# Dense-expert schedule: every hidden chunk computed before the output phase, with a deeper activation spill, re-spaced gate spreading and gathered-row pacing, and output stores moved to one queue

A Trainium2 kernel in raw Bass, reviewed for correctness before it was run.

## The reference

~~~python
import math
import jax, jax.numpy as jnp
from jax import lax
import numpy as np
D_MODEL = 1024
BATCH = 1
SEQ = 512
DEPTH = 1
CHUNK = 64
ATTN_HEADS = 8
ATTN_KV_HEADS = 2
ATTN_GROUP = ATTN_HEADS // ATTN_KV_HEADS
HEAD_DIM = D_MODEL // 16
WINDOW = 128
WINDOW_CHUNKS = WINDOW // CHUNK
ROPE_THETA = 500000.0
ROT_DIM = HEAD_DIM // 4
ATTN_SCALE = 1.0 / math.sqrt(HEAD_DIM)
HGRN_HEADS = 4
HGRN_DK = 128
HGRN_DV = (D_MODEL // 2) // HGRN_HEADS
HGRN_CHUNK = CHUNK
ATTN_Q_W = ATTN_HEADS * HEAD_DIM
ATTN_KV_W = ATTN_KV_HEADS * HEAD_DIM
HGRN_K_W = HGRN_HEADS * HGRN_DK
HGRN_V_W = HGRN_HEADS * HGRN_DV
SPLITS = (ATTN_Q_W, ATTN_KV_W, ATTN_KV_W, HGRN_K_W, HGRN_K_W, HGRN_V_W, HGRN_V_W, D_MODEL, D_MODEL)
IN_WIDTH = sum(SPLITS)
PEER_HEADS = 8
PEER_NKEYS = 128
PEER_EXPERTS = PEER_NKEYS * PEER_NKEYS
PEER_QDIM = 256
PEER_HALF = PEER_QDIM // 2
PEER_TOPK = 16
PEER_BLOCK = 128
ALPHA = (2 * DEPTH) ** 0.25
BETA = (8 * DEPTH) ** -0.25
LN_EPS = 1e-5
RMS_EPS = 1e-6
NEG_INF = -1e30
kernel_name = "hybrid_swa_hgrn2_peer_deepnorm"
def layer_norm(x, g, b):
    xf = x.astype(jnp.float32)
    mu = jnp.mean(xf, axis=-1, keepdims=True)
    var = jnp.mean(jnp.square(xf - mu), axis=-1, keepdims=True)
    y = (xf - mu) * lax.rsqrt(var + LN_EPS)
    return (y * g.astype(jnp.float32) + b.astype(jnp.float32)).astype(x.dtype)
def partial_rotary(t, positions):
    half = ROT_DIM // 2
    inv_freq = ROPE_THETA ** (-jnp.arange(0, ROT_DIM, 2, dtype=jnp.float32) / ROT_DIM)
    ang = positions.astype(jnp.float32)[..., None] * inv_freq
    cos = jnp.cos(ang)[:, :, None, :]
    sin = jnp.sin(ang)[:, :, None, :]
    tr = t[..., :ROT_DIM].astype(jnp.float32)
    t1, t2 = tr[..., :half], tr[..., half:]
    rot = jnp.concatenate([t1 * cos - t2 * sin, t2 * cos + t1 * sin], axis=-1).astype(t.dtype)
    return jnp.concatenate([rot, t[..., ROT_DIM:]], axis=-1)
def shift_chunks(t, j):
    if j == 0:
        return t
    pad = ((0, 0), (j, 0)) + ((0, 0),) * (t.ndim - 2)
    return jnp.pad(t[:, :-j], pad)
def sliding_window_gqa_sinks(q, k, v, sinks, positions):
    B, S, _ = q.shape
    nC = S // CHUNK
    q = partial_rotary(q.reshape(B, S, ATTN_HEADS, HEAD_DIM), positions)
    k = partial_rotary(k.reshape(B, S, ATTN_KV_HEADS, HEAD_DIM), positions)
    qc = q.reshape(B, nC, CHUNK, ATTN_KV_HEADS, ATTN_GROUP, HEAD_DIM)
    kc = k.reshape(B, nC, CHUNK, ATTN_KV_HEADS, HEAD_DIM)
    vc = v.reshape(B, nC, CHUNK, ATTN_KV_HEADS, HEAD_DIM)
    kb = jnp.concatenate([shift_chunks(kc, j) for j in reversed(range(WINDOW_CHUNKS))], axis=2)
    vb = jnp.concatenate([shift_chunks(vc, j) for j in reversed(range(WINDOW_CHUNKS))], axis=2)
    s = jnp.einsum('bcqhgd,bckhd->bchgqk', qc, kb).astype(jnp.float32) * ATTN_SCALE
    slot_shift = WINDOW_CHUNKS - 1 - jnp.arange(WINDOW_CHUNKS * CHUNK) // CHUNK
    valid = jnp.arange(nC)[:, None] >= slot_shift[None, :]
    s = jnp.where(valid[None, :, None, None, None, :], s, NEG_INF)
    sink = sinks.astype(jnp.float32).reshape(ATTN_KV_HEADS, ATTN_GROUP)[None, None, :, :, None, None]
    m = jnp.maximum(jnp.max(s, axis=-1, keepdims=True), sink)
    p = jnp.exp(s - m)
    w = p / (jnp.sum(p, axis=-1, keepdims=True) + jnp.exp(sink - m))
    o = jnp.einsum('bchgqk,bckhd->bcqhgd', w.astype(vb.dtype), vb)
    return o.reshape(B, S, ATTN_Q_W)
def hgrn2(q, f_logit, i, gate, lb, norm_g):
    B, S, _ = q.shape
    L = HGRN_CHUNK
    nC = S // L
    f32 = jnp.float32
    qh = jax.nn.silu(q.astype(f32)).reshape(B, nC, L, HGRN_HEADS, HGRN_DK)
    lbr = lb.reshape(HGRN_HEADS, HGRN_DK)
    fg = lbr + (1.0 - lbr) * jax.nn.sigmoid(f_logit.astype(f32).reshape(B, nC, L, HGRN_HEADS, HGRN_DK))
    kh = 1.0 - fg
    bcum = jnp.cumsum(jnp.log(fg), axis=2)
    vh = i.astype(f32).reshape(B, nC, L, HGRN_HEADS, HGRN_DV)
    q_ = qh * jnp.exp(bcum)
    k_ = kh * jnp.exp(-bcum)
    A = jnp.einsum('bclhk,bcshk->bchls', q_, k_)
    A = jnp.where(jnp.tril(jnp.ones((L, L), dtype=bool)), A, 0.0)
    o_intra = jnp.einsum('bchls,bcshv->bclhv', A, vh)
    b_last = bcum[:, :, -1]
    k_end = kh * jnp.exp(b_last[:, :, None] - bcum)
    kv = jnp.einsum('bcshk,bcshv->bchkv', k_end, vh)
    decay = jnp.exp(b_last)
    def step(state, inp):
        d, kvc = inp
        return d[..., None] * state + kvc, state
    init = jnp.zeros((B, HGRN_HEADS, HGRN_DK, HGRN_DV), f32)
    _, s_prev = lax.scan(step, init, (jnp.moveaxis(decay, 1, 0), jnp.moveaxis(kv, 1, 0)))
    s_prev = jnp.moveaxis(s_prev, 0, 1)
    o = o_intra + jnp.einsum('bclhk,bchkv->bclhv', q_, s_prev)
    o = o.reshape(B, S, HGRN_HEADS, HGRN_DV)
    o = o * lax.rsqrt(jnp.mean(jnp.square(o), axis=-1, keepdims=True) + RMS_EPS) * norm_g.astype(f32)
    o = o * jax.nn.silu(gate.astype(f32).reshape(B, S, HGRN_HEADS, HGRN_DV))
    return o.reshape(B, S, HGRN_V_W).astype(q.dtype)
def peer_ffn(x, wq, keys, u, v):
    B, S, D = x.shape
    T = B * S
    xb = x.reshape(T // PEER_BLOCK, PEER_BLOCK, D)
    f32 = jnp.float32
    def block(xt):
        q = (xt @ wq).reshape(PEER_BLOCK, PEER_HEADS, 2, PEER_HALF).astype(f32)
        s1 = jnp.einsum('thd,kd->thk', q[:, :, 0], keys[0].astype(f32))
        s2 = jnp.einsum('thd,kd->thk', q[:, :, 1], keys[1].astype(f32))
        v1, i1 = lax.top_k(s1, PEER_TOPK)
        v2, i2 = lax.top_k(s2, PEER_TOPK)
        cand = (v1[..., :, None] + v2[..., None, :]).reshape(PEER_BLOCK, PEER_HEADS, PEER_TOPK * PEER_TOPK)
        sc, ci = lax.top_k(cand, PEER_TOPK)
        e = (jnp.take_along_axis(i1, ci // PEER_TOPK, axis=-1) * PEER_NKEYS
             + jnp.take_along_axis(i2, ci % PEER_TOPK, axis=-1))
        g = jax.nn.softmax(sc, axis=-1)
        hid = jnp.einsum('thkd,td->thk', u[e], xt)
        act = jax.nn.gelu(hid.astype(f32), approximate=False)
        out = jnp.einsum('thk,thkd->td', (g * act).astype(v.dtype), v[e])
        return out.astype(xt.dtype)
    return lax.map(block, xb).reshape(B, S, D)
def setup_inputs(seed: int = 0) -> dict:
    key = jax.random.key(seed)
    ks = jax.random.split(key, 20)
    nrm = jax.random.normal
    x = nrm(ks[0], (BATCH, SEQ, D_MODEL), jnp.float32)
    positions = (jax.random.randint(ks[1], (BATCH, 1), 0, 65536, dtype=jnp.int32)
                 + jnp.arange(SEQ, dtype=jnp.int32)[None, :])
    col_scales = (1.0, 1.0, BETA, 1.0, 1.0, BETA, 1.0, 1.0, 1.0)
    col_scale = jnp.concatenate([jnp.full((w,), s, jnp.float32) for w, s in zip(SPLITS, col_scales)])
    w_in = nrm(ks[2], (DEPTH, D_MODEL, IN_WIDTH), jnp.float32) * D_MODEL ** -0.5 * col_scale
    attn_sinks = 0.5 * nrm(ks[3], (DEPTH, ATTN_HEADS), jnp.float32)
    hgrn_lb = 0.1 * nrm(ks[4], (DEPTH + 1, HGRN_K_W), jnp.float32)
    hgrn_norm_g = 1.0 + 0.02 * nrm(ks[5], (DEPTH, HGRN_DV), jnp.float32)
    w_proj_attn = nrm(ks[6], (DEPTH, ATTN_Q_W, D_MODEL), jnp.float32) * ATTN_Q_W ** -0.5 * BETA
    w_proj_hgrn = nrm(ks[7], (DEPTH, HGRN_V_W, D_MODEL), jnp.float32) * HGRN_V_W ** -0.5 * BETA
    w_out = nrm(ks[8], (DEPTH, D_MODEL, D_MODEL), jnp.float32) * D_MODEL ** -0.5 * BETA
    ln1_g = 1.0 + 0.02 * nrm(ks[9], (DEPTH, D_MODEL), jnp.float32)
    ln1_b = 0.02 * nrm(ks[10], (DEPTH, D_MODEL), jnp.float32)
    peer_wq = nrm(ks[11], (DEPTH, D_MODEL, PEER_HEADS * PEER_QDIM), jnp.float32) * D_MODEL ** -0.5
    peer_keys = nrm(ks[12], (DEPTH, 2, PEER_NKEYS, PEER_HALF), jnp.float32) * PEER_HALF ** -0.5
    peer_u = nrm(ks[13], (DEPTH, PEER_EXPERTS, D_MODEL), jnp.float32) * D_MODEL ** -0.5
    peer_v = nrm(ks[14], (DEPTH, PEER_EXPERTS, D_MODEL), jnp.float32) * BETA
    ln2_g = 1.0 + 0.02 * nrm(ks[15], (DEPTH, D_MODEL), jnp.float32)
    ln2_b = 0.02 * nrm(ks[16], (DEPTH, D_MODEL), jnp.float32)
    return {"x": x, "positions": positions, "w_in": w_in, "attn_sinks": attn_sinks,
            "hgrn_lb": hgrn_lb, "hgrn_norm_g": hgrn_norm_g, "w_proj_attn": w_proj_attn,
            "w_proj_hgrn": w_proj_hgrn, "w_out": w_out, "ln1_g": ln1_g, "ln1_b": ln1_b,
            "peer_wq": peer_wq, "peer_keys": peer_keys, "peer_u": peer_u, "peer_v": peer_v,
            "ln2_g": ln2_g, "ln2_b": ln2_b}
def reference(x, positions, w_in, attn_sinks, hgrn_lb, hgrn_norm_g, w_proj_attn, w_proj_hgrn,
              w_out, ln1_g, ln1_b, peer_wq, peer_keys, peer_u, peer_v, ln2_g, ln2_b):
    split_points = []
    acc = 0
    for w in SPLITS[:-1]:
        acc += w
        split_points.append(acc)
    lb_all = jnp.cumsum(jax.nn.softmax(hgrn_lb.astype(jnp.float32), axis=0), axis=0)
    for l in range(DEPTH):
        proj = jnp.einsum('bsd,de->bse', x, w_in[l])
        aq, ak, av, hq, hf, hi, hg, ga, gh = jnp.split(proj, split_points, axis=-1)
        attn = sliding_window_gqa_sinks(aq, ak, av, attn_sinks[l], positions)
        rec = hgrn2(hq, hf, hi, hg, lb_all[l], hgrn_norm_g[l])
        mixed = (jax.nn.sigmoid(ga) * (attn @ w_proj_attn[l])
                 + jax.nn.sigmoid(gh) * (rec @ w_proj_hgrn[l]))
        x = layer_norm(ALPHA * x + mixed @ w_out[l], ln1_g[l], ln1_b[l])
        ffn = peer_ffn(x, peer_wq[l], peer_keys[l], peer_u[l], peer_v[l])
        x = layer_norm(ALPHA * x + ffn, ln2_g[l], ln2_b[l])
    return x
_drawn_inputs = setup_inputs
def setup_inputs(seed=0):
    import zlib
    import numpy as np
    out = dict(_drawn_inputs(seed))
    spreads = {}
    factors = {'attn_sinks': 24.554, 'hgrn_lb': 6.108, 'hgrn_norm_g': 4.515, 'ln2_g': 8.19, 'ln2_b': 8.18}
    for name, (base, spread) in spreads.items():
        noise = np.random.default_rng([zlib.crc32(name.encode()), seed]).standard_normal(out[name].shape)
        drawn = base * np.exp(spread * noise) if base else spread * noise
        out[name] = __import__('jax').numpy.asarray(drawn.astype(out[name].dtype))
    for name, factor in factors.items():
        out[name] = (out[name] * factor).astype(out[name].dtype)
    return out
~~~

## The kernel before

This version passed the check below.

Parts that the change does not touch are left out, as marked.

~~~python
import math
from contextlib import ExitStack
import concourse.bass as bass
from concourse import mybir
P = 128
F32 = mybir.dt.float32
U32 = mybir.dt.uint32
I32 = mybir.dt.int32
ALU = mybir.AluOpType
ACT = mybir.ActivationFunctionType
AX_X = mybir.AxisListType.X
S, D = 512, 1024
T = S // P
KC = D // P
CH = 64
NC = S // CH
HEADS, KVH, HD = 8, 2, 64
PAIRS = HEADS // 2
ROT = HD // 4
HALF = ROT // 2
HH, DK, DV = 4, 128, 128
TOKW = HEADS * HD + 2 * KVH * HD + 2 * HH * DV
# ... lines 23 to 26 left out
PH, NK, TOPK = 8, 128, 16
NE = PH * TOPK
HIGH = TOPK // 2
CAND = HIGH * TOPK + HIGH
SCALE = 1.0 / math.sqrt(HD)
NEG = -1e30
LOWEST = -3.0e38
ALPHA = 2.0 ** 0.25
LN_EPS = 1e-5
RMS_EPS = 1e-6
RING, ITEMW = 3, 2048
TW = 256
N_HQF, N_TOK, N_MIX, N_OUT, N_WQ = 4, TOKW // TW, 3 * KC // 2, D // TW, PH
TOK_EARLY = 5
I_TOK = N_HQF
I_MIX = I_TOK + N_TOK
I_OUT = I_MIX + N_MIX
I_WQ = I_OUT + N_OUT
ITEMS = I_WQ + N_WQ
KEPT = N_HQF
RINGED = ITEMS - KEPT
SLOTS = 12
GATHERED = (0, 1)
DENSE = (2, 3)
ND = len(DENSE) * P
EXPERTS = NK
RINGED_ACT = 32
BATCH = 8
SPILL = 64
FIRST = SPILL + RINGED_ACT
UBUFS, VBUFS = 4, 6
LAST = 4
GROUP = 32
GROUPS = ND // GROUP
QUAD = 4
QUADS = ND // QUAD
GBLK = 8
EXP1_AT = 24
EXP_AT = 49
TURN_AT = 51
SPREAD_AT, SPREAD_END = 52, 82
ROOT0_Q = 44
GELU1_AT = FIRST + 12
PAIR = 2
EARLY_ROWS, PAIR_ROWS, HALF_ROWS = 204, 7, 8
HOT_ROWS = 30
MID_ROWS = 314
ACT_BACK_LEAD = 12
AT_CUM, AT_SOFT, AT_HGRN, AT_SOFT2, AT_CAUSAL, AT_STATE, AT_REC, AT_MIX, PAIR_STEP = 44, 50, 52, 56, 64, 68, 76, 90, 16
ODD_STEP, AT_OUT, OUT_STEP, HGRN_STEP, STATE_STEP = 5, 152, 9, 3, 2
ROUTE_ROWS = 6
FG_HEAD, ROPE_HEAD = 4, 6
ROUTE_STEPS = 17
GELU_M = 5
ROPE, SOFT_ARG, V_ZERO, KQ = 1, 2, 3, 4
def rows_at(i):
    return min(4 * NE, MID_ROWS + int(3.2 * min(i, EXPERTS - FIRST)) + int(1.15 * max(0, i - EXPERTS + FIRST)))
NORM1_W = min(i for i in range(EXPERTS) if rows_at(i) == 4 * NE)
def quads_by(c):
    return min(QUADS, max(0, (c - SPREAD_AT + 1) * QUADS // (SPREAD_END - SPREAD_AT)))
def at_mix(m):
    return AT_MIX + PAIR_STEP * (m // 2) + ODD_STEP * (m % 2)
assert at_mix(GELU_M) <= NE < at_mix(GELU_M + 1)
PI2_A = 6.28125
PI2_B = math.floor((2 * math.pi - PI2_A) * 2 ** 19) / 2 ** 19
PI2_C = 2 * math.pi - PI2_A - PI2_B
MAGIC = 1.5 * 2 ** 23
class Front:
    def __init__(self, name, t0, nt, item0, sem):
        self.name, self.t0, self.nt, self.item0 = name, t0, nt, item0
        self.n, self.nc = nt * P, 2 * nt
        self.xT_in = sem(f"{name}_xT_in")
        self.x_in = sem(f"{name}_x_in")
        self.proj_done = sem(f"{name}_proj_done")
        self.proj_out = sem(f"{name}_proj_out")
        self.reached = sem(f"{name}_reached")
        self.qk_turned = sem(f"{name}_qk_turned")
        self.qk_out = sem(f"{name}_qk_out")
        self.score_done = sem(f"{name}_score_done")
        self.score_out = sem(f"{name}_score_out")
        self.soft_exp = sem(f"{name}_soft_exp")
        self.soft_den = sem(f"{name}_soft_den")
        self.soft_done = sem(f"{name}_soft_done")
        self.w_turned = sem(f"{name}_w_turned")
# ... lines 111 to 145 left out
def build(nc, x, xT, w_items, keysT, pos, inv_freq, sinks, lb_logits, norm_g,
          ln1, ln2, ident_d, causal_d, chunk_d, iota_d, u_rows, v_rows, u_cols, v_cols, gates_d, act_d, out):
    with ExitStack() as ctx:
        def sb(name, shape, dt=F32):
            return ctx.enter_context(nc.sbuf_tensor(name, shape, dt))
        def sem(name):
            return ctx.enter_context(nc.semaphore(name))
        KB = 256
        arena = sb("arena", [P, 198 * KB])
        def view(kb, *dims, parts=P, dt=F32):
            n = 1
            for d in dims:
                n *= d
            a = arena[0:parts, int(kb * KB):int(kb * KB) + n]
            if dt != F32:
                a = a.bitcast(dt)
            if len(dims) == 1:
                return a
            names = "abcd"[:len(dims)]
            return a.rearrange(f"p ({' '.join(names)}) -> p {' '.join(names)}",
                               **{k: d for k, d in zip(names[1:], dims[1:])})
        rows = view(0, SLOTS, D)
        u_buf = view(48, UBUFS, KC, P)
        ring = view(64, RING, ITEMW)
        v_buf = [view(kb, D) for kb in (140, 144, 64, 68, 72, 76)]
        x1 = view(88, T, D)
        ln_gb = view(182, 2, D)
        acc = [view(190, D), x1[:, 0, :]]
        eidx = view(194, len(GATHERED), NE, dt=U32)
        gate_w = view(195, len(DENSE), PH, TOPK)
        gexp = view(196.125, PH, TOPK)
        hid = view(196.625, NE)
        wv = view(197.125, NE)
        gsum = view(197.75, PH)
        act_batch = [view(kb, BATCH, ND) for kb in (116, 124, 132, 80)]
        act_ring = [act_batch[k // BATCH][:, k % BATCH, :] for k in range(RINGED_ACT)]
        stage = [view(148, EXPERTS, GROUP), view(64, EXPERTS, GROUP)]
        g_buf = [view(148 + 8 * k, GROUPS, GBLK, GROUP) for k in range(2)]
        hot = view(164, 2, 2 * QUAD, NK)
# ... lines 185 to 188 left out
        sci = view(179.5, PH, TOPK, dt=U32)
        half_i = view(177, 2, NE, dt=U32)
        half_f = view(180, 2, NE)
        half_t = view(177, NE)
        e12 = view(181, 2, NE)
        cand = view(172, PH // 2, CAND)
        onehot = view(164, 2, NE // 2, TOPK)
        kept = [view(kb, ITEMW) for kb in (116, 124, 132, 167)]
        cand0, onehot0 = view(164, 1, CAND), view(165, 2, TOPK, TOPK)
# ... lines 198 to 224 left out
        bank = ctx.enter_context(nc.psum_tensor("bank", [P, 8, 512], F32))
# ... lines 226 to 228 left out
        A = Front("a", 0, 1, 0, sem)
        B = Front("b", 1, T - 1, RINGED, sem)
# ... lines 231 to 239 left out
        gexp_arg = sem("gexp_arg")
        gexp_done = sem("gexp_done")
        landed = [sem(f"landed{i}") for i in range(SLOTS // 2)]
        row_used = sem("row_used")
        hid_ready = sem("hid_ready")
        gelu_done = sem("gelu_done")
        gate_arg = sem("gate_arg")
        gate_exp = sem("gate_exp")
        pick_ready = sem("pick_ready")
        pick_turned = sem("pick_turned")
        pick_out = sem("pick_out")
        hot_ready = sem("hot_ready")
        g_done = sem("g_done")
        g_out = sem("g_out")
        g_stored = [sem(f"g_stored{i}") for i in range(2)]
        g_in = [sem(f"g_in{i}") for i in range(2)]
        u_in = [sem(f"u_in{i}") for i in range(UBUFS)]
        v_in = [sem(f"v_in{i}") for i in range(VBUFS)]
        h_done = sem("h_done")
        act_done = sem("act_done")
        spilled = [sem(f"spilled{k}") for k in range(2)]
        act_back = [sem(f"act_back{k}") for k in range(2)]
        w_ready = sem("w_ready")
        o_done = sem("o_done")
        var2_ready = sem("var2_ready")
        std2_ready = sem("std2_ready")
        y2_ready = sem("y2_ready")
        out_done = [sem(f"out_done{k}") for k in range(2)]
        A.tok = view(0, 1, TOKW)
        A.HQ, A.HF, A.KH = (view(7 + 2 * k, HH, A.n) for k in range(3))
        A.SQ, A.BC = view(13, 2, A.n), view(14, 2, A.n)
        A.rot = view(15, 4, 1, HEADS + KVH, HALF)
        A.qT = view(17, A.nc, HEADS, CH, parts=HD)
        A.SC = view(21, A.nc, PAIRS, P)
        A.PT = view(25, A.nc, PAIRS, P)
        A.attnT, A.recT = view(29, PAIRS, A.n), view(31, HH, A.n)
        A.kendT, A.AT, A.otok = view(33, 1, HH, DK), view(35, 1, HH, P), view(37, 1, HH, DV)
        A.ST = [view(39, HH, DV), view(41, HH, DV), state_in[:, :, :]]
        A.mixT = view(43, KC, A.n)
        A.sig = view(47, 2, 2, A.n)
        A.osq = view(49, HH, DV)
        A.act_in = view(190, KC, A.n)
        A.qTp = view(140, 2 * PH, A.n)
        A.s12 = view(156, 1, 2 * PH * NK)
        B.HQ, B.HF = view(92, HH, B.n), view(98, HH, B.n)
        B.act_in = view(104, KC, B.n)
        B.tok = view(116, B.nt, TOKW)
        B.qTp = view(116, 2 * PH, B.n)
        B.rot = view(140, 4, B.nt, HEADS + KVH, HALF)
        B.qT = view(140, B.nc, HEADS, CH, parts=HD)
        B.PT = view(140, B.nc, PAIRS, P)
        B.SC = view(152, B.nc, PAIRS, P)
        B.attnT = view(164, PAIRS, B.n)
        B.KH = view(170, HH, B.n)
        B.SQ, B.BC = view(176, 2, B.n), view(179, 2, B.n)
# ... lines 295 to 302 left out
        for F in (A, B):
            F.mx, F.snk, F.den = (mxb[:, k, 2 * F.t0:2 * F.t0 + F.nc, :] for k in range(3))
            F.decay = decayb[:, :, 2 * F.t0:2 * F.t0 + F.nc]
            F.rms = rmsb[:, F.t0:F.t0 + F.nt, :]
            F.x1 = x1[:, F.t0:F.t0 + F.nt, :]
            F.kT = F.tok[0:HD, :, K0 - KVH * P:K0].rearrange("p t (g k) -> p t g k", g=KVH)
            F.v_even, F.v_odd = F.tok[:, :, 0:KVH * HD], F.tok[:, :, KVH * HD:2 * KVH * HD]
        CONSTS = 11
        def chunk(i):
            return (SPILL + i) % EXPERTS
        def act_slot(i):
            return act_ring[(SPILL + i) % RINGED_ACT]
        def batch_spilled(eng, b):
            eng.wait_ge(spilled[b % 2], 16 * (b // 2 + 1))
        def out_units(F):
            return ([(k, t) for k in range(N_OUT - 2) for t in range(F.nt)]
                    + [(k, t) for t in range(F.nt) for k in range(N_OUT - 2, N_OUT)])
        def item(F, k):
            return kept[k] if k < KEPT else ring[:, (F.item0 + k - KEPT) % RING, :]
        def item_in(eng, F, k):
            if k < KEPT:
                eng.wait_ge(kept_in[k], 16)
            else:
                n = F.item0 + k - KEPT
                eng.wait_ge(w_in[n % RING], 16 * (n // RING + 1))
        def item_used(eng, F, k):
# ... lines 329 to 332 left out
            elif k < I_OUT:
                pair, part = (k - I_MIX) // 3, (k - I_MIX) % 3
                if part < 2:
                    eng.wait_ge(F.gate_done, 2 * pair + part + 1)
                else:
                    eng.wait_ge(F.mix_done, 2 * pair + 2)
            elif k < I_WQ:
                eng.wait_ge(F.y_done, out_units(F).index((k - I_OUT, F.nt - 1)) + 1)
            else:
                eng.wait_ge(F.pq_done, 2 * (k - I_WQ + 1))
        class Chain:
            def __init__(self, eng):
                self.eng, self.n = eng, 0
            def __call__(self, ins):
                ins.then_inc(step, 1)
                self.n += 1
                return ins
            def wait(self):
                self.eng.wait_ge(step, self.n)
# ... lines 352 to 356 left out
        def _(sp):
            def load(F, k):
                if k < KEPT:
                    sp.dma_start(item(F, k), w_items[k]).then_inc(kept_in[k], 16)
                    return
                n = F.item0 + k - KEPT
                if n >= RING:
                    old = n - RING
                    item_used(sp, *((A, old + KEPT) if old < RINGED else (B, old - RINGED + KEPT)))
                sp.dma_start(item(F, k), w_items[k]).then_inc(w_in[n % RING], 16)
            def load_xT(F):
                sp.dma_start(F.act_in, xT.rearrange("(c p) t -> p c t", p=P)[:, :, F.t0 * P:(F.t0 + F.nt) * P]
                             ).then_inc(F.xT_in, 16)
            def load_x(F):
                sp.dma_start(F.x1, x.rearrange("(t p) d -> p t d", p=P)[:, F.t0:F.t0 + F.nt, :]).then_inc(F.x_in, 16)
            load_xT(A)
            load(A, 0)
# ... lines 374 to 397 left out
            def load_u(c):
                if c >= UBUFS:
                    sp.wait_ge(h_done, c - UBUFS + 1)
                sp.dma_start(u_buf[:, c % UBUFS, :, :], u_cols[c].rearrange("p (k e) -> p k e", k=KC)
                             ).then_inc(u_in[c % UBUFS], 16)
            def load_v(i):
                if i >= VBUFS:
                    sp.wait_ge(o_done, i - VBUFS + 1)
                sp.dma_start(v_buf[i % VBUFS], v_cols[chunk(i)]).then_inc(v_in[i % VBUFS], 16)
            def load_gates(b):
                if b >= 2:
                    sp.wait_ge(w_ready, GBLK * (b - 1))
                src = gates_d.rearrange("g p (b n) -> b p g n", b=EXPERTS // GBLK)
                sp.dma_start(g_buf[b % 2].rearrange("p g c t -> p g (c t)"), src[chunk(b * GBLK) // GBLK]
                             ).then_inc(g_in[b % 2], 16)
            def spill(b):
                sp.wait_ge(act_done, BATCH * (b + 1))
                if b >= 2:
                    batch_spilled(sp, b - 2)
                sp.dma_start(act_d[b], act_batch[b % len(act_batch)].rearrange("p c t -> p (c t)")
                             ).then_inc(spilled[b % 2], 16)
            def load_act(b):
                first = EXPERTS - SPILL + BATCH * b
                sp.wait_ge(o_done, first + BATCH - RINGED_ACT)
                if b >= 2:
                    sp.wait_ge(w_ready, first - BATCH)
                sp.dma_start(act_batch[(SPILL + first) // BATCH % len(act_batch)].rearrange("p c t -> p (c t)"), act_d[b]
                             ).then_inc(act_back[b % 2], 16)
            sp.wait_ge(B.pq_done, 2 * PH)
            for c in range(FIRST + UBUFS):
                load_u(c)
                b, late = divmod(c - BATCH - UBUFS, BATCH)
                if late == 0 and 0 <= b < SPILL // BATCH:
                    spill(b)
            sp.wait_ge(idx_ready, 2 * PH)
            for i in range(2):
                load_v(i)
            for k in range(2):
                sp.wait_ge(g_stored[k], 16 * (GROUPS // 2))
            load_gates(0)
            for i in range(2, VBUFS):
                load_v(i)
            load_gates(1)
            for k in range(2):
                batch_spilled(sp, SPILL // BATCH - 2 + k)
            for i in range(EXPERTS):
                if i + VBUFS < EXPERTS:
                    load_v(i + VBUFS)
                if FIRST + UBUFS + i < EXPERTS:
                    load_u(FIRST + UBUFS + i)
                if i % GBLK == GBLK // 2 and i // GBLK + 2 < EXPERTS // GBLK:
                    load_gates(i // GBLK + 2)
                b, late = divmod(i - (EXPERTS - SPILL - ACT_BACK_LEAD), BATCH)
                if late == 0 and 0 <= b < SPILL // BATCH:
                    load_act(b)
            for n, t in enumerate(DENSE):
                sp.wait_ge(y2_ready, len(GATHERED) + n + 1)
                sp.dma_start(out[t * P:(t + 1) * P, :], x1[:, t, :]).then_inc(out_done[1], 16)
            for k in range(2):
                sp.wait_ge(out_done[k], 32)
        @block.tensor
        def _(pe):
            mm = nc.tensor.matmul
            turn = nc.tensor.transpose
            def front(F, other=None):
                n, nt = F.n, F.nt
                pe.wait_ge(F.xT_in, 16)
                if other is not None:
                    pe.wait_ge(other.pq_out, 2 * PH)
                for b in range(2 * N_HQF):
                    item_in(pe, F, b // 2)
                    w = item(F, b // 2).rearrange("p (c n) -> p c n", c=KC)
                    if b >= 4:
                        pe.wait_ge(F.proj_out, b - 3)
                    for c in range(KC):
                        last = mm(bank[:, b % 4, 0:n], w[:, c, b % 2 * P:(b % 2 + 1) * P], F.act_in[:, c, :],
                                  start=c == 0, stop=c == KC - 1)
                    last.then_inc(F.proj_done, 1)
                def project_tok(k):
                    item_in(pe, F, I_TOK + k)
                    w = item(F, I_TOK + k).rearrange("p (c n) -> p c n", c=KC)
                    for t in range(nt):
                        b = 2 * N_HQF + k * nt + t
                        pe.wait_ge(F.proj_out, b - 3)
                        for c in range(KC):
                            last = mm(bank[:, b % 4, 0:TW], F.act_in[:, c, t * P:(t + 1) * P], w[:, c, :],
                                      start=c == 0, stop=c == KC - 1)
# ... lines 485 to 491 left out
                for t in range(nt):
                    for part in range(3):
                        u = 3 * t + part
                        if u >= 4:
                            pe.wait_ge(F.qk_out, u - 3)
                        for k in range(4 if part < 2 else 2):
                            h = 4 * part + k
                            last = turn(bank[0:HD, 4 + u % 4, k * P:(k + 1) * P],
# ... lines 500 to 502 left out
                for c in range(F.nc):
                    if c >= 4:
                        pe.wait_ge(F.score_out, c - 3)
                    for j in range(PAIRS):
# ... lines 507 to 509 left out
                        if c % 2:
                            last = mm(o, q, F.kT[:, c // 2, g, :], start=True, stop=True)
                        else:
                            last = mm(o[:, 0:CH], q, F.kT[:, c // 2, g, 0:CH], start=True, stop=True)
                            if c or F.t0:
                                before = F.kT[:, c // 2 - 1, g, CH:P] if c else k_last[:, g, :]
                                last = mm(o[:, CH:P], q, before, start=True, stop=True)
                    last.then_inc(F.score_done, 1)
# ... lines 518 to 526 left out
                def times_v(c):
# ... lines 528 to 530 left out
                    for j in range(PAIRS):
# ... lines 532 to 534 left out
                        for hh in range(2):
                            o = bank[hh * HD:(hh + 1) * HD, 6 + c % 2, j * CH:(j + 1) * CH]
                            p = F.PT[:, c, j, hh * CH:(hh + 1) * CH]
                            if c % 2:
                                last = mm(o, F.tok[:, c // 2, vc], p, start=True, stop=True)
                            else:
                                first = c == 0 and F.t0 == 0
                                last = mm(o, F.v_even[:, c // 2, vz], p, start=True, stop=first)
                                if not first:
                                    before = F.v_odd[:, c // 2 - 1, vz] if c else v_last[:, vz]
                                    last = mm(o, before, p, start=False, stop=True)
                    last.then_inc(F.av_done, 1)
# ... lines 547 to 554 left out
                for t in range(nt):
# ... lines 556 to 566 left out
                    last.then_inc(F.at_done, 1)
                states = F.nc if F.t0 == 0 else F.nc - 1
                def chunk_kv(c):
                    if c >= states:
                        return
                    t, cc = c // 2, c % 2
                    pe.wait_ge(F.kend_out, t + 1)
# ... lines 574 to 689 left out
            def hidden(c):
                pe.wait_ge(u_in[c % UBUFS], 16 * (c // UBUFS + 1))
                if c >= 2:
                    pe.wait_ge(act_done, c - 1)
# ... lines 694 to 731 left out
            for c in range(FIRST):
# ... lines 733 to 735 left out
                if c == SPREAD_AT:
                    pe.wait_ge(pick_out, 2 * len(DENSE))
                hidden(c)
                for q in range(quads_by(c - 1), quads_by(c)):
# ... lines 740 to 746 left out
        def _(act):
            fn = nc.scalar.activation
            def front(F):
# ... lines 750 to 754 left out
                def copy_tok(k):
                    for t in range(nt):
                        b = 2 * N_HQF + k * nt + t
                        act.wait_ge(F.proj_done, b + 1)
                        fn(F.tok[:, t, k * TW:(k + 1) * TW], bank[:, b % 4, 0:TW],
                           ACT.Copy if k * TW < G0 else ACT.Silu).then_inc(F.proj_out, 1)
                if F is A:
                    act.wait_ge(setup_arg, 1)
# ... lines 763 to 785 left out
                for c in range(F.nc):
                    act.wait_ge(F.score_done, c + 1)
                    w = CH if c == 0 and F is A else P
                    fn(F.SC[:, c, :, 0:w], bank[:, 4 + c % 4, :].rearrange("p (j k) -> p j k", j=PAIRS)[:, :, 0:w],
                       ACT.Copy, scale=SCALE).then_inc(F.score_out, 1)
# ... lines 791 to 863 left out
                for h in range(PH):
# ... lines 865 to 867 left out
                    if h != 1:
                        copy_scores(max(h - 1, 0))
                copy_scores(PH - 1)
            front(A)
            front(B)
            def gelu(c):
                act.wait_ge(h_done, c + 1)
                if c >= FIRST:
                    act.wait_ge(o_done, c - FIRST + 1)
                elif c >= RINGED_ACT and c % BATCH == 0:
                    batch_spilled(act, (c - RINGED_ACT) // BATCH)
# ... lines 879 to 891 left out
                fn(stage[g % 2][:, :, k * QUAD:(k + 1) * QUAD].rearrange("p e t -> p t e"),
                   bank[:, 6 + q % 2, :].rearrange("p (t e) -> p t e", t=QUAD), ACT.Copy).then_inc(g_out, 1)
                if k == GROUP // QUAD - 1:
                    act.wait_ge(g_out, q + 1)
                    nc.scalar.dma_start(gates_d[g], stage[g % 2].rearrange("p e t -> p (e t)")).then_inc(g_stored[g % 2], 16)
            def root(n):
                act.wait_ge(var2_ready, n + 1)
                fn(rstd[:, :], rstd[:, :], ACT.Sqrt).then_inc(std2_ready, 1)
            def hid_gelu(n):
                act.wait_ge(hid_ready, n + 2)
                part = hid[:, n * (NE // 2):(n + 1) * (NE // 2)]
                fn(part, part, ACT.Gelu).then_inc(gelu_done, 1)
            for c in range(FIRST):
                if c == EXP1_AT:
                    act.wait_ge(gexp_arg, 2)
                    fn(gexp, gexp, ACT.Exp).then_inc(gexp_done, 1)
                if c == EXP_AT:
                    gate_exps(0)
                    gate_exps(1)
                if c == TURN_AT:
                    copy_picks(0)
                    copy_picks(1)
                gelu(c)
                for q in range(quads_by(c - 1), quads_by(c)):
                    copy_gates(q)
                    if q == ROOT0_Q:
                        root(0)
            for c in range(FIRST, EXPERTS):
                gelu(c)
                if c == GELU1_AT:
                    hid_gelu(0)
            hid_gelu(1)
            for n in range(1, T):
                root(n)
        @block.vector
        def _(dve):
            v = nc.vector
            ch = Chain(dve)
            def steps(*ins, fill=None):
                for x in ins:
                    ch(x())
                if fill:
                    fill()
                ch.wait()
            dve.wait_ge(consts_in, 16 * CONSTS)
            steps(lambda: v.tensor_tensor(lbm[:, :], lbl[:, 0, :], lbl[:, 1, :], ALU.max),
                  lambda: v.tensor_copy(pos_f[:, :], pos_i[:, :]),
                  lambda: v.memset(v_last[0:CH, :], 0.0))
            v.tensor_tensor(lbl[:, :, :], lbl[:, :, :], lbm[:, :].unsqueeze(1).to_broadcast([P, 2, HH]), ALU.subtract).then_inc(setup_arg, 1)
            steps(lambda: v.tensor_tensor(ang[:, :, :], pos_f[:, :].unsqueeze(2).to_broadcast([P, T, HALF]),
                                          freq[:, :].unsqueeze(1).to_broadcast([P, T, HALF]), ALU.mult))
            steps(lambda: v.tensor_scalar(turns[:, :, :], ang[:, :, :], 1.0 / (2 * math.pi), None, ALU.mult))
            steps(lambda: v.tensor_scalar(turns[:, :, :], turns[:, :, :], MAGIC, None, ALU.add))
            steps(lambda: v.tensor_scalar(turns[:, :, :], turns[:, :, :], MAGIC, None, ALU.subtract))
            for part in (PI2_A, PI2_B, PI2_C):
                steps(lambda: v.scalar_tensor_tensor(out=ang[:, :, :], in0=turns[:, :, :], scalar=-part,
                                                     in1=ang[:, :, :], op0=ALU.mult, op1=ALU.add))
            steps(lambda: v.tensor_scalar(trig[:, 1, :, :], ang[:, :, :], 3.1415925, -3.1415925, ALU.min, ALU.max))
            steps(lambda: v.tensor_scalar(trig[:, 0, :, :], trig[:, 1, :, :], -1.0, None, ALU.mult))
            steps(lambda: v.tensor_tensor(trig[:, 0, :, :], trig[:, 0, :, :], trig[:, 1, :, :], ALU.min))
            steps(lambda: v.tensor_scalar(trig[:, 0, :, :], trig[:, 0, :, :], math.pi / 2, None, ALU.add))
            dve.sem_inc(setup_arg, 1)
# ... lines 954 to 958 left out
            def rows_until(q):
                while done[0] < q:
                    r = done[0]
                    s, t, k = r % SLOTS, r // (2 * NE), r % NE
                    if r % (2 * NE) < NE:
                        if t and k == NE // 2:
                            dve.wait_ge(row_used, r)
                            dve.sem_inc(hid_ready, 1)
                        dve.wait_ge(landed[s // 2], 32 * (r // SLOTS + 1))
                        v.tensor_tensor_reduce(rows[:, s, :], rows[:, s, :], x1[:, t, :], 1.0, 0.0,
                                               ALU.mult, ALU.add, hid[:, k:k + 1]).then_inc(row_used, 1)
                    else:
                        if k == 0:
                            dve.wait_ge(row_used, r)
                            dve.sem_inc(hid_ready, 1)
                            dve.wait_ge(gexp_done, t + 1)
                            normalise(gexp)
                            weights(t + 1, slice(0, NE // 2 if t else NE))
                            steps(lambda: v.tensor_scalar(acc[t], x1[:, t, :], ALPHA, None, ALU.mult))
                        if t and k == NE // 2:
                            weights(t + 2, slice(NE // 2, NE))
                        dve.wait_ge(landed[s // 2], 32 * (r // SLOTS + 1))
                        dve.wait_ge(row_used, r)
                        v.scalar_tensor_tensor(out=acc[t], in0=rows[:, s, :], scalar=wv[:, k:k + 1], in1=acc[t],
                                               op0=ALU.mult, op1=ALU.add).then_inc(row_used, 1)
                    done[0] += 1
            done = [0]
            def forget_gates(F):
                dve.wait_ge(F.proj_out, 4 if F is A else 2 * KEPT)
                for h in range(HH):
                    ch(v.tensor_scalar(F.HF[:, h, :], F.HF[:, h, :], omlb[:, h:h + 1], lbv[:, h:h + 1], ALU.mult, ALU.add))
# ... lines 990 to 1007 left out
            def front(F, rows_until):
# ... lines 1009 to 1033 left out
                sink = sinkc[:, :].unsqueeze(1).to_broadcast([P, nch, PAIRS])
                steps(lambda: v.tensor_reduce(F.mx, F.SC, AX_X, ALU.max))
                steps(lambda: v.tensor_tensor(F.mx, F.mx, sink, ALU.max))
                steps(lambda: v.tensor_tensor(F.snk, sink, F.mx, ALU.subtract),
                      lambda: v.tensor_scalar(F.mx, F.mx, -1.0, None, ALU.mult))
# ... lines 1039 to 1223 left out
            def one_hots(d, first):
                dve.wait_ge(pick_out, 2 * (d + 1))
                for q in range(d * QUADS // len(DENSE), (d + 1) * QUADS // len(DENSE)):
                    if q >= 2:
                        dve.wait_ge(g_done, q - 1)
# ... lines 1229 to 1233 left out
                    v.tensor_tensor(out[:, 1, :, :], out[:, 1, :, :],
                                    gT[d][:, ts].unsqueeze(2).to_broadcast([P, QUAD, NK]), ALU.mult).then_inc(hot_ready, 1)
                    rows_until(first + HOT_ROWS * (q + 1) // QUADS)
            def weigh(i):
                if i < EXPERTS - SPILL:
                    dve.wait_ge(act_done, SPILL + i + 1)
                else:
                    b = (i - (EXPERTS - SPILL)) // BATCH
                    dve.wait_ge(act_back[b % 2], 16 * (b // 2 + 1))
                b = i // GBLK
# ... lines 1244 to 1247 left out
            def second_norm(n, y):
                dve.sem_inc(route_gate, 1)
                layer_norm(n, y, y, var2_ready, std2_ready, y2_ready)
            def dense_norm(n, t):
                dve.wait_ge(o_done, EXPERTS - LAST + n + 1)
                for half in range(2):
                    xs = x1[:, t, half * 512:(half + 1) * 512]
                    ch(v.scalar_tensor_tensor(out=xs, in0=xs, scalar=ALPHA, in1=bank[:, 2 * n + half, :],
                                              op0=ALU.mult, op1=ALU.add))
                ch.wait()
                second_norm(len(GATHERED) + n, x1[:, t, :])
            forget_gates(A)
            rotate(A)
# ... lines 1261 to 1284 left out
            for part in range(PH // PAIR):
                route_part(GATHERED[1], part, PH // PAIR, e12, store1, first, PAIR_ROWS)
                first += PAIR_ROWS
            softmax_arg()
            dve.wait_ge(idx_ready, 2 * PH)
            for d, t in enumerate(DENSE):
                for half in range(2):
                    route_part(t, half, 2, e12d[d], None, first, HALF_ROWS)
                    first += HALF_ROWS
                gate_args(d)
            for d in range(len(DENSE)):
                gate_weights(d)
            rows_until(2 * NE)
            dve.wait_ge(row_used, 2 * NE)
            dve.wait_ge(ln_in, 64)
            dve.sem_inc(route_gate, 1)
            one_hots(0, first)
            norm_stats(acc[0], var2_ready)
            one_hots(1, first)
            norm_scale(0, acc[0], acc[0], std2_ready, y2_ready)
            rows_until(MID_ROWS)
            for i in range(EXPERTS):
                weigh(i)
                rows_until(rows_at(i))
                if i == NORM1_W:
                    dve.wait_ge(row_used, 4 * NE)
                    second_norm(1, acc[1])
            for n, t in enumerate(DENSE):
                dense_norm(n, t)
        @block.gpsimd
        def _(pool):
            for t in GATHERED:
                for phase, table in enumerate((u_rows, v_rows)):
                    for k in range(NE):
                        r = (2 * t + phase) * NE + k
                        if phase == 0 and k % TOPK == 0:
                            pool.wait_ge(idx_ready, PH * t + k // TOPK + 1)
                        if r >= SLOTS and r % 2 == 0:
                            pool.wait_ge(row_used, r - SLOTS + 2)
                        pool.indirect_dma_start(rows[:, r % SLOTS, :], None, table,
                                                bass.IndirectOffsetOnAxis(eidx[:, t, k:k + 1], 0)
                                                ).then_inc(landed[r % SLOTS // 2], 16)
            for t in GATHERED:
                pool.wait_ge(y2_ready, t + 1)
                pool.dma_start(out[t * P:(t + 1) * P, :], acc[t]).then_inc(out_done[0], 16)
def kernel(**inputs):
    import numpy as np
    import concourse.bacc as bacc
    from concourse.bass_utils import run_bass_kernel_spmd
    nc = bacc.Bacc("TRN2", target_bir_lowering=False, num_devices=1)
    arrays = {}
    def dram(name, a):
        a = np.ascontiguousarray(a)
        arrays[name] = a
        return nc.dram_tensor(name, a.shape, mybir.dt.from_np(a.dtype), kind="ExternalInput").ap()
    def get(name):
        return np.asarray(inputs[name])
    def blocks(w, n):
        return w.reshape(w.shape[0] // P, P, n, w.shape[1] // n).transpose(2, 1, 0, 3).reshape(n, P, -1)
    x = get("x")[0]
    u, w = get("peer_u")[0], get("peer_v")[0]
    w_in = get("w_in")[0]
    widths = (HEADS * HD, KVH * HD, KVH * HD, HH * DK, HH * DK, HH * DV, HH * DV, D, D)
    q, k, v, hq, hf, hi, hg, ga, gh = np.split(w_in, np.cumsum(widths)[:-1], axis=1)
    gates = [blocks(w, KC) for w in (ga, gh)]
    branch = [blocks(get(n)[0], KC) for n in ("w_proj_attn", "w_proj_hgrn")]
    mix = []
    for m in range(0, KC, 2):
        mix += [np.concatenate([g[k] for g in gates], axis=1) for k in (m, m + 1)]
        mix.append(np.concatenate([w[k] for k in (m, m + 1) for w in branch], axis=1))
    items = np.concatenate([blocks(np.concatenate([hf, hq], axis=1), N_HQF),
                            blocks(np.concatenate([q, k, v, hi, hg], axis=1), N_TOK), np.stack(mix),
                            blocks(get("w_out")[0], N_OUT), blocks(get("peer_wq")[0], N_WQ)])
    causal = np.kron(np.eye(2, dtype=np.uint32), np.triu(np.ones((CH, CH), np.uint32)))
    chunk = np.tile((np.arange((T - 1) * P) % CH != 0).astype(np.float32), (P, 1))
    freq = (np.float32(500000.0) ** (-np.arange(0, ROT, 2, dtype=np.float32) / np.float32(ROT))).astype(np.float32)
    args = [
# ... lines 1362 to 1372 left out
        dram("iota_d", np.tile(np.arange(NK, dtype=np.float32), (P, 1))),
# ... lines 1374 to 1376 left out
        nc.dram_tensor("gates_d", (GROUPS, P, EXPERTS * GROUP), F32, kind="Internal").ap(),
        nc.dram_tensor("act_d", (SPILL // BATCH, P, BATCH * ND), F32, kind="Internal").ap(),
    ]
    out = nc.dram_tensor("out_d", (S, D), F32, kind="ExternalOutput").ap()
    build(nc, *args, out)
    r = run_bass_kernel_spmd(nc, [arrays], core_ids=[0])
    return r.results[0]["out_d"].reshape(1, S, D)
~~~

## The change

The change raises the spilled activations from 64 to 96 chunks, so that with the 32 ringed slots all 128 hidden chunks run before the output matmuls begin. The gate spreading is stretched over the longer hidden phase. More gathered rows are processed beside the one-hot work, with a simpler row rate during the output phase. All four output tiles are stored from the sync queue on one semaphore, so the Pool queue ends with its gathers.

~~~diff
--- before.py
+++ after.py
@@ -51,9 +51,9 @@
 ND = len(DENSE) * P
 EXPERTS = NK
 RINGED_ACT = 32
 BATCH = 8
-SPILL = 64
+SPILL = 96
 FIRST = SPILL + RINGED_ACT
 UBUFS, VBUFS = 4, 6
 LAST = 4
 GROUP = 32
@@ -61,17 +61,17 @@
 QUAD = 4
 QUADS = ND // QUAD
 GBLK = 8
 EXP1_AT = 24
-EXP_AT = 49
-TURN_AT = 51
-SPREAD_AT, SPREAD_END = 52, 82
+EXP_AT = 50
+TURN_AT = 52
+SPREAD_AT, SPREAD_END = 56, 114
 ROOT0_Q = 44
-GELU1_AT = FIRST + 12
+GELU1_AT = 112
 PAIR = 2
 EARLY_ROWS, PAIR_ROWS, HALF_ROWS = 204, 7, 8
-HOT_ROWS = 30
-MID_ROWS = 314
+HOT_ROWS = 96
+MID_ROWS = 390
 ACT_BACK_LEAD = 12
 AT_CUM, AT_SOFT, AT_HGRN, AT_SOFT2, AT_CAUSAL, AT_STATE, AT_REC, AT_MIX, PAIR_STEP = 44, 50, 52, 56, 64, 68, 76, 90, 16
 ODD_STEP, AT_OUT, OUT_STEP, HGRN_STEP, STATE_STEP = 5, 152, 9, 3, 2
 ROUTE_ROWS = 6
@@ -79,9 +79,9 @@
 ROUTE_STEPS = 17
 GELU_M = 5
 ROPE, SOFT_ARG, V_ZERO, KQ = 1, 2, 3, 4
 def rows_at(i):
-    return min(4 * NE, MID_ROWS + int(3.2 * min(i, EXPERTS - FIRST)) + int(1.15 * max(0, i - EXPERTS + FIRST)))
+    return min(4 * NE, MID_ROWS + int(3.2 * min(i, EXPERTS - FIRST)) + int(1.0 * max(0, i - EXPERTS + FIRST)))
 NORM1_W = min(i for i in range(EXPERTS) if rows_at(i) == 4 * NE)
 def quads_by(c):
     return min(QUADS, max(0, (c - SPREAD_AT + 1) * QUADS // (SPREAD_END - SPREAD_AT)))
 def at_mix(m):
@@ -263,9 +263,9 @@
         o_done = sem("o_done")
         var2_ready = sem("var2_ready")
         std2_ready = sem("std2_ready")
         y2_ready = sem("y2_ready")
-        out_done = [sem(f"out_done{k}") for k in range(2)]
+        out_done = sem("out_done")
         A.tok = view(0, 1, TOKW)
         A.HQ, A.HF, A.KH = (view(7 + 2 * k, HH, A.n) for k in range(3))
         A.SQ, A.BC = view(13, 2, A.n), view(14, 2, A.n)
         A.rot = view(15, 4, 1, HEADS + KVH, HALF)
@@ -423,9 +423,9 @@
                     sp.wait_ge(w_ready, first - BATCH)
                 sp.dma_start(act_batch[(SPILL + first) // BATCH % len(act_batch)].rearrange("p c t -> p (c t)"), act_d[b]
                              ).then_inc(act_back[b % 2], 16)
             sp.wait_ge(B.pq_done, 2 * PH)
-            for c in range(FIRST + UBUFS):
+            for c in range(EXPERTS):
                 load_u(c)
                 b, late = divmod(c - BATCH - UBUFS, BATCH)
                 if late == 0 and 0 <= b < SPILL // BATCH:
                     spill(b)
@@ -449,13 +449,12 @@
                     load_gates(i // GBLK + 2)
                 b, late = divmod(i - (EXPERTS - SPILL - ACT_BACK_LEAD), BATCH)
                 if late == 0 and 0 <= b < SPILL // BATCH:
                     load_act(b)
-            for n, t in enumerate(DENSE):
-                sp.wait_ge(y2_ready, len(GATHERED) + n + 1)
-                sp.dma_start(out[t * P:(t + 1) * P, :], x1[:, t, :]).then_inc(out_done[1], 16)
-            for k in range(2):
-                sp.wait_ge(out_done[k], 32)
+            for n, t in enumerate(GATHERED + DENSE):
+                sp.wait_ge(y2_ready, n + 1)
+                sp.dma_start(out[t * P:(t + 1) * P, :], acc[t] if t in GATHERED else x1[:, t, :]).then_inc(out_done, 16)
+            sp.wait_ge(out_done, 16 * T)
         @block.tensor
         def _(pe):
             mm = nc.tensor.matmul
             turn = nc.tensor.transpose
@@ -915,10 +914,8 @@
                 for q in range(quads_by(c - 1), quads_by(c)):
                     copy_gates(q)
                     if q == ROOT0_Q:
                         root(0)
-            for c in range(FIRST, EXPERTS):
-                gelu(c)
                 if c == GELU1_AT:
                     hid_gelu(0)
             hid_gelu(1)
             for n in range(1, T):
@@ -1323,11 +1320,8 @@
                             pool.wait_ge(row_used, r - SLOTS + 2)
                         pool.indirect_dma_start(rows[:, r % SLOTS, :], None, table,
                                                 bass.IndirectOffsetOnAxis(eidx[:, t, k:k + 1], 0)
                                                 ).then_inc(landed[r % SLOTS // 2], 16)
-            for t in GATHERED:
-                pool.wait_ge(y2_ready, t + 1)
-                pool.dma_start(out[t * P:(t + 1) * P, :], acc[t]).then_inc(out_done[0], 16)
 def kernel(**inputs):
     import numpy as np
     import concourse.bacc as bacc
     from concourse.bass_utils import run_bass_kernel_spmd
~~~

## The check

The check is the build for the chip, then a run in the instruction-level simulator with its race detector on. The run must end, and the outputs must be finite and agree with the reference within bounds. The ways it can end:

A. it passes
B. a data race: two accesses to the same memory (SBUF, PSUM or DRAM) that nothing orders, a PSUM bank conflict among them
C. a semaphore race: a wait that different increments can meet, or an increment or clear that is not ordered with a wait and can change what the wait sees
D. deadlock or hang: instructions wait on each other for ever, whether the build finds the cycle, the simulator stops, or the run times out
E. NaN or inf turns up in an output or on the way
F. wrong values: finite, but they differ from the reference by more than the check allows
G. a read of memory that was never written or still holds another tile's data, or an access out of bounds
H. the build refuses the kernel: no space, an operand or instruction that the hardware rules do not allow, or a check of the builder such as low-precision accumulation
I. the chip stops the program with an error

## The review, before the run

**Activation ring and spill (most at stake).** `FIRST` becomes 128 = `EXPERTS`, `chunk(i)` is (96+i)%128 and `act_slot(i)` is slot i%32.
- `spill(b)` fires at c = 12+8b. Batch 11 fires at c = 100, inside `range(EXPERTS)`.
- `gelu(c)` at c = 32, 40, … 120 waits for batches 0..11, so each of the 12 spills is finished before its slots are rewritten.
- `spill(b)` needs `act_done` 8b+8. The u chunks it needs are already queued, so no cycle forms with `load_u`.
- Each `spilled` semaphore gets six increments of 16. The final `batch_spilled(sp, 10 + k)` waits for 96 on each, which is exact.

**Reload.** `load_act(b)` fires at i = 20+8b, so b = 11 fires at i = 108.
- It targets batch (16+b)%4 = b%4, the slots of outputs 8b..8b+7, and waits `o_done` ≥ 8b+8.
- The `w_ready` wait is 24+8b. That needs `weigh(23+8b)`, whose data came from reload b-2, already issued. It also needs gate block b+2, loaded at i = 4+8b. There is no cycle, and reloads that share `act_back[b % 2]` stay separated.
- `weigh(i)` for i < 32 waits `act_done` ≥ 97+i, at most 128. Later i use reload (i-32)//8, which matches `chunk(i)` = i-32.
- `act_d` is sized from `SPILL`, giving 12 batches.

**Gate spreading.** `quads_by(55)` = 0, `quads_by(112)` = 62 and `quads_by(113)` = 64, so all 64 quads fit before c = 128. At most two quads fall in one chunk, over banks 6 and 7. PE and ACT use the same ranges. `load_v(0)` now follows `h_done` ≥ 124, after the last quad, which keeps the earlier order. `stage` and `g_buf`/`v_buf` overlap, but the `g_stored` waits still separate them.

**Gathered rows against GELU: the place that deserves the least trust.** `hid_gelu(0)` sits at c = 112 and waits `hid_ready` ≥ 2, which DVE signals at row 320. Row 384 makes DVE wait for that GELU.
- The visible steps suggest `first` = 204+28+32 = 264 when `one_hots` starts; its initial assignment is omitted.
- The one-hots then stop at row 360, below 384. Row 320 passes near q = 37, long before ACT copies q = 61 at c = 112.
- A deadlock would need the row-384 wait to fall inside the one-hots, hence `first` above 288. That would not fit the old `MID_ROWS` of 314 with `HOT_ROWS` of 30.
- `rows_until(MID_ROWS)` reaches row 384 only after both `one_hots` calls and `norm_scale(0, …)`. ACT can reach c = 112 without further DVE work, since all hot tiles are out.
- Row 384 raises `hid_ready` to 3, and ACT runs `hid_gelu(1)` after chunk 127. Row 448 falls at i = 59, and nothing blocks ACT there.
- ACT rewrites `hid[:, 0:64]` while DVE writes columns from 64 up, so the two are disjoint.

**Row tail.** `rows_at(i)` is min(512, 390+i), so `NORM1_W` is 122 and exists. `root(1)` on ACT comes after `hid_gelu(1)` and waits only for `var2_ready` 2. `root(0)` at q = 44 follows `norm_stats`, which runs after q = 31.

**Pick timing.** `EXP_AT` 50, `TURN_AT` 52 and `SPREAD_AT` 56 keep their order. PE still waits for `pick_out` before the first quad, so moving the transposes should not create a bank conflict.

**Output stores.** SP waits `y2_ready` 1..4 in the order the norms finish. `acc[0]` and `acc[1]` (`x1[:, 0, :]`) have no later writer in the code shown. The four DMAs add 64 to `out_done` and the only wait is `16 * T` = 64, so no partial count can satisfy it.

**Omitted code.** The PE output loop is not shown. Before the change it already stopped issuing hidden chunks after 32 of 128 outputs, so some bound at `EXPERTS` exists, and with `FIRST` = 128 it should issue none. `gelu`'s `c >= FIRST` branch is simply unused.

**Numerics.** Chunk order in the accumulation changes and nothing else does. No dtype changes.

Chances: A 0.89, B 0.03, C 0.01, D 0.04, E 0.005, F 0.01, G 0.005, H 0.005, I 0.005.

Forecast: A.

## The result

The version passed the check. It also gave the right result on a Trainium2 chip.

## An earlier try

An earlier version of this change failed with a semaphore race:

~~~text
SemaphoreRace: SP (I-805) increments semaphore 254:out_done from 32 to 48 and is not ordered after Pool (I-11647)'s wait for it >= 32, which can be met by Pool (I-11631) (incremented it to 16), Pool (I-11633) (incremented it to 32) and also by Pool (I-11633) (incremented it to 32) and this update: on hardware the wait may pass after either.
~~~

From that version to this one:

~~~diff
--- before.py
+++ after.py
@@ -444,21 +444,21 @@
                 if i + VBUFS < EXPERTS:
                     load_v(i + VBUFS)
                 if FIRST + UBUFS + i < EXPERTS:
                     load_u(FIRST + UBUFS + i)
                 if i % GBLK == GBLK // 2 and i // GBLK + 2 < EXPERTS // GBLK:
                     load_gates(i // GBLK + 2)
                 b, late = divmod(i - (EXPERTS - SPILL - ACT_BACK_LEAD), BATCH)
                 if late == 0 and 0 <= b < SPILL // BATCH:
                     load_act(b)
-            for n, t in enumerate(DENSE):
-                sp.wait_ge(y2_ready, len(GATHERED) + n + 1)
-                sp.dma_start(out[t * P:(t + 1) * P, :], x1[:, t, :]).then_inc(out_done, 16)
+            for n, t in enumerate(GATHERED + DENSE):
+                sp.wait_ge(y2_ready, n + 1)
+                sp.dma_start(out[t * P:(t + 1) * P, :], acc[t] if t in GATHERED else x1[:, t, :]).then_inc(out_done, 16)
             sp.wait_ge(out_done, 16 * T)
         @block.tensor
         def _(pe):
             mm = nc.tensor.matmul
             turn = nc.tensor.transpose
             def front(F, other=None):
                 n, nt = F.n, F.nt
                 pe.wait_ge(F.xT_in, 16)
                 if other is not None:
@@ -1315,21 +1315,18 @@
                     for k in range(NE):
                         r = (2 * t + phase) * NE + k
                         if phase == 0 and k % TOPK == 0:
                             pool.wait_ge(idx_ready, PH * t + k // TOPK + 1)
                         if r >= SLOTS and r % 2 == 0:
                             pool.wait_ge(row_used, r - SLOTS + 2)
                         pool.indirect_dma_start(rows[:, r % SLOTS, :], None, table,
                                                 bass.IndirectOffsetOnAxis(eidx[:, t, k:k + 1], 0)
                                                 ).then_inc(landed[r % SLOTS // 2], 16)
-            for t in GATHERED:
-                pool.wait_ge(y2_ready, t + 1)
-                pool.dma_start(out[t * P:(t + 1) * P, :], acc[t]).then_inc(out_done, 16)
 def kernel(**inputs):
     import numpy as np
     import concourse.bacc as bacc
     from concourse.bass_utils import run_bass_kernel_spmd
     nc = bacc.Bacc("TRN2", target_bir_lowering=False, num_devices=1)
     arrays = {}
     def dram(name, a):
         a = np.ascontiguousarray(a)
         arrays[name] = a
~~~

## Why

**Output stores: the place an earlier try decides.** In that try SP stored the dense tiles and Pool the gathered tiles, and all four DMAs raised one `out_done`. The race detector refused it. A Pool wait for 32 could be met by Pool's two increments, or by a count that included SP's update from 32 to 48.

The shown difference to the passing version is only the stores. SP issues all four in `for n, t in enumerate(GATHERED + DENSE):`, and Pool no longer touches the semaphore. The version before the change passed too; there each of the two `out_done` semaphores had one issuing queue, and the printed wait on each asked for that queue's whole 32.

SP's `sp.wait_ge(out_done, 16 * T)` asks for 64, the sum of all four increments. No subset of the stores can meet it. Each store is ordered after its norm by `sp.wait_ge(y2_ready, n + 1)`, and the norms finish in the order gathered 0, gathered 1, dense 0, dense 1. No later writer of `acc[0]` or `acc[1]` is printed.

**Spill and reload.** `SPILL // BATCH` is 12. `spill(b)` fires at c = 12+8b, the last at c = 100, inside `range(EXPERTS)`. `gelu(c)` at c = 32, 40, … 120 waits for batches 0 to 11 before rewriting their slots. `load_act(b)` fires at i = 20+8b, the last at 108, and `sp.wait_ge(o_done, first + BATCH - RINGED_ACT)` frees its slots. Its `w_ready` wait of 24+8b needs reload b-2 and gate block b+2, and SP issued both earlier in its own order.

**GELU of gathered tile 1.** `one_hots` paces rows by `first + HOT_ROWS * (q + 1) // QUADS`. With `first` = 264, the sum 204+28+32 that the review worked out, it ends at row 360. Row 320, which gives ACT its second `hid_ready`, is passed at q = 37. Row 384, where DVE needs that GELU's result, comes in `rows_until(MID_ROWS)`, after every hot tile is out.

ACT reaches `hid_gelu(0)` at c = 112, after copying quad 61. Had `HOT_ROWS` been 128, row 384 would fall at q = 60. DVE would then wait for the GELU while ACT, before that GELU in its code, waited for quad 61, whose hot tile DVE makes later. That would be a deadlock (not run; `first` and the body of `weights` rest on omitted lines).

**`GELU1_AT`.** On ACT the `GELU1_AT` test now sits in `for c in range(FIRST):`, with c up to 127. Had the constant stayed `FIRST + 12`, it would be 140. `hid_gelu(0)` would never be issued, and half of tile 1 would go without its GELU. If `weights(t + 2, …)` waits for a third `gelu_done`, as its argument suggests, DVE would hang at row 448 (not run; the body of `weights` is omitted). The new value 112 is inside the loop.

**Gate spreading and row tail.** `quads_by(113)` is 64, so all quads finish before c = 128. SP's `g_stored` waits come before `load_gates(0)` and before the v buffers that overlap `stage[1]`. `rows_at(122)` is 512, so `NORM1_W` exists.

**Not settled.** No printed Pool line waits on `out_done`, so where the wait in the message came from is unknown. An end-of-stream wait added by the build would fit. The PE output loop and `weights` are not printed, and the margins above have not been tried.

## On a chip

This version also gave the right result on a Trainium2 chip, though that run shows nothing of completion orders it did not meet. The Trainium skill's "DMA: Bandwidth & Descriptors" says that completion is not in issue order on one queue and that two transfers in flight on one semaphore can fill a count early. The wait here is for the whole sum of the four stores, so a partial count does not meet it.

## The review in hindsight

The forecast was right. The step on the place it trusted least decides: `first` = 264 puts the end of `one_hots` at row 360, short of row 384, and row 320 at q = 37, well before ACT's c = 112.

One argument is too weak. "The four DMAs add 64 to `out_done` and the only wait is `16 * T` = 64, so no partial count can satisfy it" would have cleared the earlier try as well. There the only printed wait was also for 64, yet the detector found a Pool wait for 32. What differs in this version is that one queue issues every increment, which the review does not use as a reason.

The remark that `first` above 288 "would not fit the old `MID_ROWS`" is also loose. `rows_until` with a target already passed simply does nothing, so the old constants do not exclude it. The sum of the three row budgets is the better ground.

## What to carry to other kernels

When stores from several queues are merged onto one completion semaphore, count every wait on it, including ones that the printed source may not show; here two issuing queues failed, and one queue with a wait for the full sum passed. When a loop is shortened or folded into another, recheck each constant that names a trip of the old loop. When row pacing is moved earlier, find the first row that waits on another engine and place it against that engine's own order.
